# A change to a kernel

A Trainium2 kernel in raw Bass. Each change is traced through the code before it is run; then its result is given, and at the end why.

## The inputs

From the reference program:

~~~python
D_MODEL = 2048
BATCH = 1
SEQ = 512
DEPTH = 2
DEC_BATCH = 1
DEC_SEQ = 64
PAST_LEN = 512
CHUNK = 64
Q_BLOCK = 128
N_A_LAYERS = DEPTH // 2
N_B_LAYERS = DEPTH - N_A_LAYERS
FOX_HEADS = 16
FOX_HEAD_DIM = D_MODEL // FOX_HEADS
FOX_WIDTH = FOX_HEADS * FOX_HEAD_DIM
FOX_IN = 4 * FOX_WIDTH + FOX_HEADS
FOX_FORGET_BIAS = 3.0
MLA_HEADS = 16
Q_LORA_RANK = 512
KV_LORA_RANK = 512
QK_NOPE_DIM = 128
QK_ROPE_DIM = 64
V_HEAD_DIM = 128
MLA_WIDTH = MLA_HEADS * V_HEAD_DIM
MLA_IN = Q_LORA_RANK + MLA_WIDTH
MLA_SCALE = (QK_NOPE_DIM + QK_ROPE_DIM) ** -0.5
FOX_SCALE = FOX_HEAD_DIM ** -0.5
ROPE_THETA = 10000.0
NORM_EPS = 1e-6
NEG_INF = -1e30
kernel_name = 'yoco_fox_mla_streaming_encoder'
~~~

The reference program's inputs, by name, type and shape:

~~~text
x_prompt: float32 [1, 512, 2048]
x_sample: float32 [1, 64, 2048]
cache_fox_k: float32 [1, 1, 512, 16, 128]
cache_fox_v: float32 [1, 1, 512, 16, 128]
cache_fox_logf: float32 [1, 1, 512, 16]
cache_mla_ckv: float32 [1, 512, 512]
cache_mla_krope: float32 [1, 512, 64]
fox_norm_g: float32 [1, 2048]
fox_w_in: float32 [1, 2048, 8208]
fox_b_f: float32 [1, 16]
fox_q_norm_g: float32 [1, 128]
fox_k_norm_g: float32 [1, 128]
fox_w_out: float32 [1, 2048, 2048]
kv_norm_g: float32 [2048]
mla_w_dkv: float32 [2048, 576]
mla_ckv_norm_g: float32 [512]
mla_krope_norm_g: float32 [64]
mla_w_ukv: float32 [512, 16, 256]
mla_knope_norm_g: float32 [128]
mla_norm_g: float32 [1, 2048]
mla_w_in: float32 [1, 2048, 2560]
mla_qa_norm_g: float32 [1, 512]
mla_w_uq: float32 [1, 512, 16, 192]
mla_qnope_norm_g: float32 [1, 128]
mla_qrope_norm_g: float32 [1, 64]
mla_w_out: float32 [1, 2048, 2048]
~~~

## The kernel

This version passes the check below. Parts that the changes do not touch are left out, as marked.

~~~python
from contextlib import ExitStack
import numpy as np
import concourse.bass as bass
from concourse import mybir
F32 = mybir.dt.float32
F32R = mybir.dt.float32r
BF16 = mybir.dt.bfloat16
ALU = mybir.AluOpType
ACT = mybir.ActivationFunctionType
AX = mybir.AxisListType
P = 128
D_MODEL, SEQ, NEW, PAST = 2048, 512, 64, 512
HEADS, HD = 16, 128
# ... lines 14 to 21 left out
NT = SEQ // P
TT = NT + 1
SM = NT
KT = D_MODEL // P
LT = LAT // P
UK = 2
RAW_FOX = 2
# ... lines 29 to 32 left out
    def __init__(self, sem, per=1, unit=1, credit=0):
        self.sem, self.per, self.unit, self.credit = sem, per, unit, credit
    def grant(self, eng):
        eng.sem_inc(self.sem, self.credit * self.unit)
    def wait(self, eng, step, k):
        v = (step * self.per + k + self.credit) * self.unit
        if not isinstance(v, int) or v > 0:
            eng.wait_ge(self.sem, v)
# ... lines 41 to 44 left out
        return eng.matmul(out, x, ident, start=True, stop=True)
    return eng.transpose(out, x, ident)
def steps(eng, n, body):
# ... lines 48 to 55 left out
        self.nc, self.ctx, self.dram = nc, ctx, dram
# ... lines 57 to 60 left out
        self.W = self.Y + 40960
        self.bank = [ctx.enter_context(nc.psum_tensor(f"bank{b}", [P, 512], F32)) for b in range(8)]
        self.used = []
# ... lines 64 to 75 left out
    def sem(self, name, per=1, unit=1, credit=0):
# ... lines 77 to 88 left out
class Gemm:
    def __init__(self, c, tag, src, steps_, units, kk, n, raw, act, gain, place, slots=2, wplace=None):
        self.slots = slots
        self.c, self.src, self.steps, self.units, self.kk, self.n, self.raws = c, src, steps_, units, kk, n, raw
        self.hi, self.lo, self.smp = act
        self.gain = gain
        assert units % raw == 0 or raw >= units * steps_
        self.raw = [place(f"{tag}_raw{i}", [P, kk, n]) for i in range(raw)]
# ... lines 97 to 101 left out
        self.w_lo = c.sem(f"{tag}_w_lo", units)
        self.used = c.sem(f"{tag}_used", units)
        self.done = c.sem(f"{tag}_done", NT)
    def load(self, eng, h, u):
        self.w_lo.wait(eng, h, u - self.raws + 1)
        eng.dma_start(self.raw[u % self.raws][:], self.src[h, u]).then_inc(self.arrived[u % self.raws].sem, 16)
    def make_hi(self, eng, h, u):
        self.arrived[u % self.raws].wait(eng, h, u // self.raws + 1)
        self.used.wait(eng, h, u - self.slots + 1)
        raw, hi = self.raw[u % self.raws], self.whi[u % self.slots]
        if self.gain is None:
            op = eng.activation(hi[:], raw[:], ACT.Copy)
        else:
            for k in range(self.kk):
                K = u * self.kk + k
                op = eng.activation(hi[:, k, :], raw[:, k, :], ACT.Copy, scale=self.gain[:, K:K + 1])
        op.then_inc(self.w_hi.sem, 1)
    def make_lo(self, eng, h, u):
        self.w_hi.wait(eng, h, u + 1)
        raw, hi, lo = self.raw[u % self.raws], self.whi[u % self.slots], self.wlo[u % self.slots]
        hi32 = hi[:].bitcast(F32)
        if self.gain is None:
            op = eng.tensor_tensor(lo[:], raw[:], hi32, ALU.subtract)
        else:
            for k in range(self.kk):
                K = u * self.kk + k
                op = eng.scalar_tensor_tensor(lo[:, k, :], raw[:, k, :], self.gain[:, K:K + 1], hi32[:, k, :],
                                              ALU.mult, ALU.subtract)
        op.then_inc(self.w_lo.sem, 1)
    def multiply(self, eng, h, u, t):
        out = self.c.bank[t][:, 0:self.n]
        whi, wlo = self.whi[u % self.slots], self.wlo[u % self.slots]
        first, last = u == 0, u == self.units - 1
        for k in range(self.kk):
            K = u * self.kk + k
            if t < SM:
                a_hi, a_lo = self.hi[:, K, t * P:(t + 1) * P], self.lo[:, K, t * P:(t + 1) * P]
                pairs = [(a_hi, whi), (a_hi, wlo), (a_lo, whi)]
            else:
                pairs = [(self.smp[:, K, :], whi), (self.smp[:, K, :], wlo)]
            for i, (a, w) in enumerate(pairs):
                op = eng.matmul(out, a, w[:, k, :], start=(first and k == 0 and i == 0),
                                stop=(last and k == self.kk - 1 and i == len(pairs) - 1))
        if t == SM:
            op.then_inc(self.used.sem, 1)
        elif last:
            op.then_inc(self.done.sem, 1)
def three(hi_a, lo_a, hi_b, lo_b):
    return [(hi_a, hi_b), (hi_a, lo_b), (lo_a, hi_b)]
class Transposer:
# ... lines 152 to 154 left out
        self.hi, self.lo, self.smp = act
# ... lines 156 to 158 left out
    def jobs(self):
        out, last = [], {}
# ... lines 161 to 175 left out
    def pe(self, eng, part=slice(None)):
        for i, b, ks, s, prev in self.jobs()[part]:
            if prev is not None:
                eng.wait_ge(self.lo_out.sem, prev + 1)
            for j, k in enumerate(ks):
                if s:
                    op = eng.transpose(self.c.bank[b][:, j * NEW:(j + 1) * NEW],
                                       self.src[0:NEW, SM, k * P:(k + 1) * P], self.ident[0:NEW, 0:NEW])
                else:
                    for t in range(NT):
                        op = eng.transpose(self.c.bank[b][:, t * P:(t + 1) * P],
                                           self.src[:, t, k * P:(k + 1) * P], self.ident[:, :])
            op.then_inc(self.turned.sem, 1)
    def act(self, eng, part=slice(None)):
        for i, b, ks, s, _ in self.jobs()[part]:
            src, hi, lo = self.views(b, ks, s)
            eng.wait_ge(self.turned.sem, i + 1)
            eng.activation(hi, src, ACT.Copy).then_inc(self.hi_out.sem, 1)
    def dve(self, eng, part=slice(None)):
        for i, b, ks, s, _ in self.jobs()[part]:
            src, hi, lo = self.views(b, ks, s)
            eng.wait_ge(self.hi_out.sem, i + 1)
            eng.tensor_tensor(lo, src, hi.bitcast(F32), ALU.subtract).then_inc(self.lo_out.sem, 1)
class Front:
# ... lines 200 to 203 left out
        self.c, self.K = c, K
        self.hi, self.lo, self.smp = K.act
# ... lines 206 to 209 left out
        self.one, self.F, self.nF = (place(f"a_{n}", [HEADS, TIME]) for n in ("one", "F", "nF"))
# ... lines 211 to 231 left out
        K, d = self.K, self.c.dram
# ... lines 233 to 338 left out
    def dve_scan(self, dve):
        z, e, lf, F, one = self.z, self.e, self.lf, self.F, self.one
# ... lines 341 to 372 left out
        I = self.K.ident
# ... lines 374 to 380 left out
class Consts:
    def __init__(self, c):
# ... lines 383 to 398 left out
        self.o_fox = c.at("o_fox", [HD, HEADS, SEQ + NEW], F32, c.Y)
        self.act = (c.at("x_hi", [P, KT, SEQ], F32R, c.X), c.at("x_lo", [P, KT, SEQ], F32R, c.X + 32768),
                    c.at("x_smp", [P, KT, 2 * NEW], F32R, c.X + 65536))
class FoxHead:
# ... lines 403 to 412 stand in the diff
# ... lines 413 to 448 left out
        self.v_hi, self.v_lo = s("b_v_hi"), s("b_v_lo")
        self.tanh, self.gated, self.scaled = s("b_tanh"), s("b_gated"), s("b_scaled")
# ... lines 451 to 456 left out
# ... lines 457 to 462 stand in the diff
    def _nth(self, name):
        i = self.jobs[name][1]
        return i % 3, i // 3 + 1
    def wait_ready(self, eng, g, name):
        b, k = self._nth(name)
        self.ready[b].wait(eng, g, k)
# ... lines 469 to 471 left out
    def wait_out_of(self, eng, g, name):
        b, k = self._nth(name)
        self.free[b].wait(eng, g, k)
# ... lines 475 to 478 left out
    def split_views(self, name):
# ... lines 480 to 491 left out
        if name[0] == "p":
            j = int(name[1])
            hi, lo = self.pt[j]
# ... lines 495 to 503 left out
        for src, hi, lo in self.split_views(name):
# ... lines 505 to 512 left out
        for src, hi, lo in self.split_views(name):
# ... lines 514 to 527 left out
        raw = self.raw[0:NEW, SM, :, :].rearrange("p s d -> p (s d)")
# ... lines 529 to 642 left out
        K, b = self.K, self.bank(name)
# ... lines 644 to 648 left out
        elif name in ("q", "k"):
            for t in range(NT):
                op = eng.transpose(b[:, t * P:(t + 1) * P], self.raw[:, t, "qk".index(name), :], K.ident[:, :])
        elif name in ("s0", "s1", "s2", "s3"):
# ... lines 653 to 659 left out
        elif name in ("sa", "sb"):
# ... lines 661 to 699 left out
def block_b(c, K, proj):
# ... lines 701 to 703 left out
    G = Gemm(c, "b", d["w_fox"], HEADS, KT // UK, UK, 512, RAW_FOX, act, K.g_fox, place)
    H = FoxHead(c, K, place)
    A = Front(c, K, H, place.cur[0])
    o_all = K.o_fox
    U, R = G.units, G.raws
    cached = "cache_k"
    zero = H.zero
    with nc.Block() as block:
        @block.sync
        def _(sp):
            def body(h, last, g):
                for u in range(U):
# ... lines 716 to 718 left out
                    if g is not None and u == 0:
# ... lines 720 to 722 left out
                        sp.dma_start(d["out_fv"][g][0:NEW, SM, :], H.raw[0:NEW, SM, 2, :]).then_inc(H.out.sem, 16)
# ... lines 724 to 730 stand in the diff
                        H.ck_lo.wait(sp, g, 1)
                        H.v_lo.wait(sp, g, 1)
# ... lines 733 to 746 left out
            body(0, False, None)
# ... lines 748 to 758 stand in the diff
            pool.memset(H.ss[:], 1.0).then_inc(zero.sem, 1)
# ... lines 760 to 782 left out
        def _(act_):
            def body(h, last, g):
                for s in range(5 * U):
# ... lines 786 to 791 left out
                    if g is None:
# ... lines 793 to 798 left out
                        if s == 26:
                            A.act_logits(act_)
# ... lines 801 to 810 stand in the diff
                            H.act_split(act_, g, cached)
                        if s == 3:
# ... lines 813 to 819 stand in the diff
                                elif name == "sb":
                                    H.act_exp(act_, g, "sa")
                                    H.act_exp(act_, g, "sb")
# ... lines 823 to 826 left out
                                elif name == "on":
# ... lines 828 to 833 stand in the diff
                            act_.wait_ge(A.root.sem, 1)
                        if t == 0 and g is not None:
                            H.v_lo.wait(act_, g, 1)
                            H.gated.wait(act_, g, 1)
# ... lines 838 to 849 left out
            H.wait_out_of(act_, HEADS - 2, "ont")
            body(None, True, HEADS - 1)
        @block.vector
        def _(dve):
# ... lines 854 to 856 left out
            def body(h, last, g):
                for s in range(5 * U):
# ... lines 859 to 866 left out
                    if g is None:
# ... lines 868 to 871 left out
                        if s == 26:
                            A.dve_rows(dve)
                            A.dve_logits(dve)
# ... lines 875 to 884 stand in the diff
                            H.dve_split(dve, g, cached)
                        if s == 2:
                            H.dve_norm(dve, g)
                        if s == 4:
# ... lines 889 to 895 stand in the diff
                                elif name[0] == "s":
# ... lines 897 to 905 stand in the diff
            A.dve_x(dve, 0)
            dve.wait_ge(A.gain_in.sem, 17)
            G.make_lo(dve, 0, 0)
# ... lines 909 to 915 left out
        def _(pe):
            def body(h, last, g):
                for s in range(5 * U):
                    u, t = s // 5, s % 5
                    if h is not None:
                        if t == 0:
                            G.w_lo.wait(pe, h, u + 1)
# ... lines 923 to 929 left out
                        G.multiply(pe, h, u, t)
                        if g is None and t == SM:
                            for v in A.FORGET.get(u, ()):
                                A.pe_forget(pe, v)
                            if u == 4:
# ... lines 935 to 941 stand in the diff
                            else:
# ... lines 943 to 949 stand in the diff
# ... lines 950 to 954 left out
class OutProj:
    def __init__(self, c, K, tag, w, o, act, resid, base, finish, raw, lead):
        self.c, self.o, self.act, self.resid, self.lead = c, o, act, resid, lead
        self.ahead = None
        place = c.packer(base)
        self.G = Gemm(c, tag, w, D_MODEL // 512, KT // UK, UK, 512, raw, act, None, place)
        self.res = [place(f"{tag}_res{i}", [P, TT, 512]) for i in range(2)]
        self.tmp = place(f"{tag}_tmp", [NEW, 512])
        self.hi_o, self.lo_o = c.sem(f"{tag}_hi_o"), c.sem(f"{tag}_lo_o")
        self.res_in = [c.sem(f"{tag}_res_in{i}", 2, 16) for i in range(2)]
        self.moved, self.summed, self.rows_out = c.sem(f"{tag}_moved"), c.sem(f"{tag}_summed"), c.sem(f"{tag}_rows_out", TT)
        self.finish = finish(c, K, tag, place, self.rows_out)
    def load_next(self, sp, n, u):
        m = n * self.G.units + u + self.G.raws
        if m < self.G.steps * self.G.units:
            self.G.load(sp, m // self.G.units, m % self.G.units)
    def split_hi(self, act_, u):
        hi, _, smp = self.act
        k = slice(u * UK, (u + 1) * UK)
# ... lines 974 to 979 stand in the diff
        dve.wait_ge(self.hi_o.sem, u + 1)
        dve.tensor_tensor(lo[:, k, :], self.o[:, k, 0:SEQ], hi[:, k, :].bitcast(F32), ALU.subtract)
        dve.tensor_tensor(smp[:, k, NEW:2 * NEW], self.o[:, k, SEQ:SEQ + NEW], smp[:, k, 0:NEW].bitcast(F32),
                          ALU.subtract).then_inc(self.lo_o.sem, 1)
        self.G.make_lo(dve, 0, u)
    def multiply(self, pe, u, t):
# ... lines 986 to 992 stand in the diff
        U, N = G.units, G.steps
        left = [range(self.lead if n == 0 else 0, U) for n in range(N)]
# ... lines 995 to 1010 stand in the diff
                        if self.ahead and n == N - 1 and u == 4:
                            for m in range(2):
                                self.ahead.load(sp, 0, m)
# ... lines 1014 to 1021 stand in the diff
                F.pool(pool)
            @block.scalar
            def _(act_):
                for n in range(N):
                    for u in left[n]:
                        if n == 0:
                            self.split_hi(act_, u)
                        elif u:
                            G.make_hi(act_, n, u)
                        if n == N - 1 and u:
                            F.act_unit(act_, u - 1)
# ... lines 1033 to 1046 stand in the diff
                    for u in left[n]:
                        if n == 0:
                            self.split_lo(dve, u)
                        elif u:
                            G.make_lo(dve, n, u)
# ... lines 1052 to 1058 stand in the diff
                    F.dve_ready(dve, n)
                    for t in range(NT):
                        G.done.wait(dve, n, t + 1)
                        dve.tensor_tensor(F.dst(n, t), c.bank[t][:, :], res[n % 2][:, t, :], ALU.add).then_inc(rows_out.sem, 1)
                    moved.wait(dve, n, 1)
# ... lines 1064 to 1070 stand in the diff
                    for u in left[n]:
                        for t in range(TT):
                            if n == 0:
                                self.multiply(pe, u, t)
                                continue
                            if t == 0:
                                G.w_lo.wait(pe, n, u + 1)
                            if u == 0:
                                rows_out.wait(pe, n - 1, t + 1)
# ... lines 1080 to 1086 stand in the diff
        self.x1 = c.at("x1", [P, TT, D_MODEL], F32, c.Y)
# ... lines 1088 to 1090 left out
        self.T = Transposer(c, "c", self.x1, K.act, K.ident, KT, banks=(5, 6), smp_banks=(7,))
# ... lines 1092 to 1096 left out
    def sp_step(self, sp, n):
        self.rows_out.wait(sp, n, TT)
# ... lines 1099 to 1103 left out
    def pool(self, pool):
# ... lines 1105 to 1111 stand in the diff
        pool.tensor_tensor(self.ss2[:], self.ss4[:, :, 0:2], self.ss4[:, :, 2:4], ALU.add).then_inc(self.total.sem, 1)
        pool.wait_ge(self.total.sem, 1)
        pool.tensor_tensor(self.ss[:], self.ss2[:, :, 0], self.ss2[:, :, 1], ALU.add).then_inc(self.total.sem, 1)
        pool.wait_ge(self.total.sem, 2)
        pool.tensor_scalar(self.ss[:], self.ss[:], 1.0 / D_MODEL, EPS, ALU.mult, ALU.add).then_inc(self.total.sem, 1)
        pool.wait_ge(self.total.sem, 3)
        pool.tensor_tensor(K.rstd1[:], self.ss[:], self.half[:], ALU.pow).then_inc(self.total.sem, 1)
        pool.wait_ge(self.total.sem, 4)
        pool.tensor_scalar(K.half_rstd1[:], K.rstd1[:], 0.5, None, ALU.mult).then_inc(self.total.sem, 1)
    def act_step(self, act_, n):
        if n == 0:
            act_.wait_ge(self.init.sem, 2)
        for t in range(TT):
            self.rows_out.wait(act_, n, t + 1)
            if n:
                self.squared.wait(act_, n - 1, t + 1)
            act_.activation(self.sq[0:rows(t), t, :], self.x1[0:rows(t), t, n * 512:(n + 1) * 512], ACT.Square,
                            accum_out=self.ss4[0:rows(t), t, n:n + 1]).then_inc(self.squared.sem, 1)
    def part(self, u):
        a = 5 * (u // 2)
        return slice(0, 0) if u >= 6 else slice(a + 2, a + 5) if u % 2 else slice(a, a + 2)
    def act_unit(self, act_, u):
        self.T.act(act_, self.part(u))
    def dve_unit(self, dve, u):
# ... lines 1136 to 1150 stand in the diff
        self.y = [place(f"y{i}", [P, TT, 512]) for i in range(2)]
# ... lines 1152 to 1160 left out
    def sp_step(self, sp, n):
        self.rows_out.wait(sp, n, TT)
        for q, t in ((P, slice(0, NT)), (NEW, slice(SM, TT))):
            sp.dma_start(self.c.dram["out_y"][0:q, t, n * 512:(n + 1) * 512], self.y[n % 2][0:q, t, :]).then_inc(self.stored.sem, 16)
# ... lines 1165 to 1168 left out
            self.stored.wait(dve, n - 2, 2)
# ... lines 1170 to 1176 stand in the diff
        self.c = (y("c_hi", [P, LT, SEQ], F32R), y("c_lo", [P, LT, SEQ], F32R), y("c_smp", [P, LT, 2 * NEW], F32R))
# ... lines 1178 to 1191 left out
    H = ROPE // 2
# ... lines 1193 to 1201 left out
def block_de(c, K, S, fin, Gd, Gf):
# ... lines 1203 to 1206 left out
    Gm = Gemm(c, "m", d["w_mla"], 5, KT // UK, UK, 512, 2, K.act, K.g_mla, place, wplace=wide)
# ... lines 1208 to 1213 left out
    U, N = KT // UK, HEADS // 2
    place = c.packer(S.late_at + 13824)
    raw = place("d_raw", [P, TT, LAT + ROPE])
# ... lines 1217 to 1243 left out
    th, gated = s("d_tanh", TT), s("d_gated", TT)
# ... lines 1245 to 1249 left out
    e_out = s("e_out", 2, 16, credit=1)
# ... lines 1251 to 1256 stand in the diff
    def store_gate(sp, g):
        gated.wait(sp, g, TT)
        for n, t in ((P, slice(0, NT)), (NEW, slice(SM, TT))):
# ... lines 1260 to 1297 left out
        dve.tensor_tensor(flat(q[:])[:, :, 0:HD], v[:, :, 0:HD], wide_to(e_rstd[:, 0:M], HD), ALU.mult).then_inc(sc.sem, 1)
# ... lines 1299 to 1316 stand in the diff
# ... lines 1317 to 1328 left out
                    if (G, n, u) == (Ge, 6, 0):
                        Gm.w_lo.wait(sp, 4, U)
# ... lines 1331 to 1336 left out
            tail.sp = finish
# ... lines 1338 to 1344 stand in the diff
            pool.wait_ge(init.sem, 3)
# ... lines 1346 to 1353 left out
            pool.wait_ge(Tq.lo_out.sem, len(Tq.jobs()))
# ... lines 1355 to 1374 left out
                rotate_queries(pool, N - 1)
# ... lines 1376 to 1382 stand in the diff
                    if n < 2:
# ... lines 1384 to 1386 left out
                    for t in range(NT):
                        G.done.wait(act_, n, t + 1)
                        act_.activation(x[:, :, t, :], c.bank[t][:, 0:2 * BR].rearrange("p (h d) -> p h d", h=2),
                                        ACT.Copy).then_inc(e_took.sem, 1)
                    G.used.wait(act_, n, G.units)
                    act_.activation(x[0:NEW, :, SM, :], c.bank[SM][NEW:2 * NEW, 0:2 * BR].rearrange("p (h d) -> p h d", h=2),
                                    ACT.Copy).then_inc(e_took_lo.sem, 1)
                elif G is Gd or n == 0:
# ... lines 1395 to 1404 left out
                    G.used.wait(act_, n, U)
                    act_.activation(raw[0:NEW, SM, a:a + w], c.bank[SM][NEW:2 * NEW, 0:w], ACT.Copy).then_inc(took_lo.sem, 1)
                else:
# ... lines 1408 to 1414 left out
                    G.used.wait(act_, n, U)
                    if g:
                        gated.wait(act_, g - 1, TT)
                    act_.activation(lat_lo[:], c.bank[SM][NEW:2 * NEW, :], ACT.Copy).then_inc(g_lo.sem, 1)
                    g_sum.wait(act_, g, 1)
# ... lines 1420 to 1427 stand in the diff
                        took_smp.wait(act_, n + 1, 1)
                        w = LAT + ROPE if n == 0 else LAT
                        act_.activation(sq[:, :, 0:w], raw[:, :, 0:w], ACT.Square).then_inc(sqd.sem, 1)
                    if (G, n, u) == (Gm, 0, 3):
                        act_.wait_ge(loads.sem, 16 * n_loads)
                        act_.activation(S.kr[0][0:ROPE, SEQ:SEQ + PAST], pkr[:], ACT.Copy)
                        act_.activation(S.kr[0][ROPE:, SEQ:SEQ + PAST], pkr[:], ACT.Copy).then_inc(past_hi.sem, 1)
# ... lines 1435 to 1447 left out
                    if (G, n, u) == (Ge, 7, 0):
                        act_.wait_ge(pc_in.sem, 16)
                        Gm.used.wait(act_, 4, U)
                        act_.activation(S.pc[0][:], pc[:], ACT.Copy).then_inc(past_hi.sem, 1)
# ... lines 1452 to 1458 left out
        def _(dve):
            e_out.grant(dve)
            def take(G, n):
# ... lines 1462 to 1474 left out
                else:
                    g = n - 1
                    for t in range(NT):
                        th.wait(dve, g, t + 1)
                        y = gate[:, t, :]
                        dve.scalar_tensor_tensor(y, y, 1.0, c.bank[t][:, :], ALU.add, ALU.mult).then_inc(gated.sem, 1)
# ... lines 1481 to 1483 left out
# ... lines 1484 to 1491 stand in the diff
                        if n == 0:
# ... lines 1493 to 1511 left out
                    if (G, n, u) == (Gm, 0, 4):
                        dve.wait_ge(init.sem, 3)
                        dve.wait_ge(past_hi.sem, 1)
                        dve.tensor_tensor(S.kr[1][0:ROPE, SEQ:SEQ + PAST], pkr[:], S.kr[0][0:ROPE, SEQ:SEQ + PAST].bitcast(F32),
                                          ALU.subtract).then_inc(past_lo.sem, 1)
                    if (G, n, u) == (Gm, 0, 6):
# ... lines 1518 to 1521 left out
                        dve.tensor_tensor(S.kr[1][0:ROPE, SEQ + PAST:], c.bank[6][0:ROPE, 0:NEW],
                                          S.kr[0][0:ROPE, SEQ + PAST:].bitcast(F32), ALU.subtract).then_inc(kr_lo.sem, 1)
# ... lines 1524 to 1531 left out
                    if (G, n, u) == (Ge, 7, 0):
                        dve.wait_ge(past_hi.sem, 2)
                        dve.tensor_tensor(S.pc[1][:], pc[:], S.pc[0][:].bitcast(F32), ALU.subtract).then_inc(past_lo.sem, 1)
# ... lines 1535 to 1545 left out
        @block.tensor
# ... lines 1547 to 1553 stand in the diff
                    for t in range(TT):
                        if u == 0 and last is Ge:
                            e_took.wait(pe, m, t + 1) if t < SM else e_took_smp.wait(pe, m, 1)
                        elif u == 0 and last is Gm and m:
                            gated.wait(pe, m - 1, t + 1)
# ... lines 1559 to 1561 left out
                    if (G, n, u) == (Gm, 0, 5):
                        pe.wait_ge(normed.sem, 1)
                        Tc.pe(pe)
                        pe.wait_ge(Tc.lo_out.sem, len(Tc.jobs()))
# ... lines 1566 to 1575 left out
class MlaHead:
# ... lines 1577 to 1583 left out
        self.c, self.K, self.S = c, K, S
        self.G = G
# ... lines 1586 to 1627 left out
        self.v_lo = s("f_v_lo", TT)
# ... lines 1629 to 1640 left out
    def wait_ready(self, eng, g, name):
        b, k = self.job(name)
        self.ready[b].wait(eng, g, k)
# ... lines 1644 to 1652 left out
    def wait_out_of(self, eng, g, name):
        b, k = self.job(name)
        self.free[b].wait(eng, g, k)
# ... lines 1656 to 1659 left out
    def split_views(self, name):
# ... lines 1661 to 1664 left out
        if name in full:
            hi, lo = full[name]
# ... lines 1667 to 1678 left out
        hi, lo = self.pt[j]
        a = j * P - self.first[j]
        return [(b[:, j * P:], hi[:, a:], lo[:, a:])]
    def pe_tile(self, eng, h, tau):
        S, G = self.S, self.G
# ... lines 1684 to 1690 left out
        for k in range(LT):
            if tau < 2 * NT:
                hi, lo = (S.c[0], S.c[1]) if tau < NT else S.pc
# ... lines 1694 to 1704 left out
        K, S, b = self.K, self.S, self.bank(name)
# ... lines 1706 to 1710 left out
        I = K.ident
# ... lines 1712 to 1721 left out
        elif name in ("kp", "ka"):
# ... lines 1723 to 1725 left out
        elif name in ("s0", "s1", "s2", "s3"):
# ... lines 1727 to 1733 left out
        elif name in ("sa", "sb"):
# ... lines 1735 to 1773 left out
        elif name in self.SPLITS:
# ... lines 1775 to 1829 left out
        elif name in ("sa", "sb"):
# ... lines 1831 to 1887 left out
    def dve_values(self, eng, h, b):
        self.v_hi.wait(eng, h, b + 1)
        if b < NT:
            src = self.c.bank[b][:, :].rearrange("p (t n) -> p t n", t=2)[:, :, HD:]
            hi, lo = self.v[:, 2 * b:2 * b + 2, 0, :], self.v[:, 2 * b:2 * b + 2, 1, :]
        else:
            src, hi, lo = self.kv_new[:, HD:], self.v[0:NEW, 2 * NT, 0, :], self.v[0:NEW, 2 * NT, 1, :]
        eng.tensor_tensor(lo, src, hi.bitcast(F32), ALU.subtract).then_inc(self.v_lo.sem, 1)
def block_f(c, K, S, G, tail):
# ... lines 1897 to 1899 left out
    H = MlaHead(c, K, S, G, xplace)
    assert xplace.cur[0] <= c.Y, (xplace.cur[0], c.Y)
    started = lambda g: not isinstance(g, int) or g > 0
    with nc.Block() as block:
        @block.sync
        def _(sp):
# ... lines 1906 to 1927 left out
        def _(pool):
# ... lines 1929 to 1941 left out
        def _(act_):
# ... lines 1943 to 1975 left out
        def _(dve):
# ... lines 1977 to 2011 left out
        def _(pe):
# ... lines 2013 to 2026 left out
def block_g(c, K, o):
    place = c.packer(c.X + 36864)
    act = (place("g_ohi", [P, KT, SEQ], F32R), place("g_olo", [P, KT, SEQ], F32R), place("g_osmp", [P, KT, 2 * NEW], F32R))
    OutProj(c, K, "g", c.dram["w_out2"], o, act, c.dram["x1"], place.cur[0], FinishG, raw=4, lead=0).block()
def program(nc, dram):
# ... lines 2032 to 2038 stand in the diff
        S = Shared(c)
        Gd = Gemm(c, "d", dram["w_dkv"], 2, KT // UK, UK, 288, 2, K.act, K.g_kv, c.packer(S.late_at))
        proj.ahead = Gd
        proj.block()
        c.release_old()
        Gf = Gemm(c, "f", dram["w_ukv"], HEADS, 1, LT, 2 * HD, 1, (None, None, None), None, c.packer(S.gate_at), slots=1)
        Gf.used = Gf.done
# ... lines 2046 to 2094 left out
OUTS = {
# ... lines 2096 to 2102 left out
SCRATCH = {
# ... lines 2104 to 2111 left out
def kernel(**inputs):
# ... lines 2113 to 2116 left out
    dram = {n: nc.dram_tensor(n, list(v.shape), F32, kind="ExternalInput").ap() for n, v in arrays.items()}
    dram.update({n: nc.dram_tensor(n, s, F32, kind="ExternalOutput").ap() for n, s in OUTS.items()})
    dram.update({n: nc.dram_tensor(n, s, F32, kind="Internal").ap() for n, s in SCRATCH.items()})
# ... lines 2120 to 2128 left out
~~~

## The check

Each version is built for the chip and then run in the instruction-level simulator with its race detector on. The run must end, and the outputs must be finite and agree with the reference within bounds. A version can fail by a data race, a semaphore race, a deadlock, NaN or inf, wrong values, a read of memory that it has not written, or a refusal by the build. The simulator fills memory that was never written with NaN and refuses most reads of bytes that still belong to an earlier tile. The race detector takes semaphore waits and drains, with what follows from them, as order. Queue order serves between TensorE's matmuls and transposes, except in the row-tile case below; on another engine it does not order a compute instruction's write after an earlier compute instruction's read, whatever the distance. It also counts as data races, when nothing orders them, two engines on one PSUM bank and 32-partition quadrant, reads included; two matmuls from different row tiles of one tiling mode into one bank and quadrant; and two Pool instructions in which different Q7 cores both read or both write the same 16 partitions, the cores being counted from each operand's start partition. A wait on an engine's compute instruction covers its earlier compute instructions. Most reads of SBUF or PSUM bytes last written under another tensor's name are refused, padding included.

## Change 1, to the kernel above

~~~diff
--- before.py
+++ after.py
@@ -403,10 +403,12 @@
     NAMES = ["new_qk", "q", "k", "s3", "s2", "s1", "s0", "sa", "sb", "p0", "p1", "p2", "p3", "pn", "g", "o", "on",
              "ont"]
     SLOTS = [9, 9, 9, 13, 15, 17, 19, 21, 22, 27, 27, 27, 30, 30, 30, 33, 35, 38]
+    LAST = [9, 9, 9, 13, 15, 16, 17, 18, 19, 23, 23, 23, 26, 26, 26, 29, 30, 33]
     SPLITS = ["cache_k", "new_qk", "q", "k", "p0", "p1", "p2", "p3", "pn"]
     def __init__(self, c, K, place):
         self.c, self.K = c, K
         self.jobs = {n: (s, i) for i, (n, s) in enumerate(zip(self.NAMES, self.SLOTS))}
+        self.slots = {False: dict(zip(self.NAMES, self.SLOTS)), True: dict(zip(self.NAMES, self.LAST))}
         self.raw = place("b_raw", [P, TT, 4, HD])
         self.qk2 = place("b_qk2", [P, TT, 2, HD])
         self.ss, self.rstd, self.half = place("b_ss", [P, 2 * TT]), place("b_rstd", [P, 2 * TT]), place("b_half", [P, 2 * TT])
@@ -457,6 +459,7 @@
         self.ck_in, self.cv_in = s("b_ck_in", 1, 16), s("b_cv_in", 1, 16)
         self.out = s("b_out", 4, 16)
         self.zero = s("b_zero")
+        self.o_out = s("b_o_out")
         self.warm = place("b_warm", [P, 1])
     def bank(self, name):
         return self.c.bank[5 + self.jobs[name][1] % 3]
@@ -724,7 +727,7 @@
                         H.normed.wait(sp, g, 1)
                         sp.dma_start(d["out_fk"][g][:, 0:NT, :], H.raw[:, 0:NT, 1, :]).then_inc(H.out.sem, 16)
                         sp.dma_start(d["out_fk"][g][0:NEW, SM, :], H.raw[0:NEW, SM, 1, :]).then_inc(H.out.sem, 16)
-                    if h is None and u < proj.lead:
+                    if h is None:
                         proj.load_next(sp, 0, u)
                 if h is not None:
                     if g is not None:
@@ -748,11 +751,15 @@
             with sp.Fori(1, HEADS - 1) as h:
                 body(h, False, h - 1)
             body(HEADS - 1, True, HEADS - 2)
-            G.w_lo.wait(sp, HEADS - 1, U)
             for u in range(proj.G.raws):
+                G.w_lo.wait(sp, HEADS - 1, U - proj.G.raws + u + 1)
                 proj.G.load(sp, 0, u)
             body(None, True, HEADS - 1)
             sp.wait_ge(H.out.sem, HEADS * 4 * 16)
+            H.v_lo.wait(sp, HEADS - 1, 1)
+            H.gated.wait(sp, HEADS - 1, 1)
+            H.wait_ready(sp, HEADS - 1, "k")
+            proj.load_res(sp, 0)
             sp.wait_ge(A.out.sem, 32)
         @block.gpsimd
         def _(pool):
@@ -801,10 +808,13 @@
                             A.act_soft(act_)
                         if s == 31:
                             act_.activation(H.warm[:], K.one_col[:], ACT.Tanh)
-                    if h is None and s == 0:
+                    if h is not None and last and s == 5 * (U - 1):
+                        G.used.wait(act_, h, U - 1)
                         proj.split_hi(act_, 0)
-                    if h is None and s % 5 == 1 and s // 5 + 1 < proj.lead:
+                    if h is None and s % 5 == 1 and s // 5 + 1 < U - 1:
                         proj.split_hi(act_, s // 5 + 1)
+                    if h is None and s == 5 * (U - 2) + 1:
+                        proj.G.make_hi(act_, 0, U - 1)
                     if g is not None:
                         if s == 0:
                             H.act_squares(act_, g)
@@ -813,7 +823,7 @@
                             H.act_values(act_, g)
                         if s == 4:
                             H.act_tanh(act_, g)
-                        for name, (slot, _) in H.jobs.items():
+                        for name, slot in H.slots[h is None].items():
                             if slot + 1 == s:
                                 if name in H.SPLITS:
                                     H.act_split(act_, g, name)
@@ -828,6 +838,13 @@
                                     H.act_new_out_lo(act_, g)
                                 elif name == "ont":
                                     H.act_new_out(act_, g, o_all)
+                                if name == "o" and h is None:
+                                    act_.wait_ge(H.o_out.sem, 1)
+                                    proj.split_rows_hi(act_, U - 1)
+                                if name == "ont" and h is None:
+                                    H.wait_out_of(act_, g, name)
+                                    proj.split_new_hi(act_, U - 1)
+                                    proj.G.make_hi(act_, 1, 0)
                     if h is not None and s >= 5 * (U - 1) + 1:
                         t = s - 5 * (U - 1) - 1
                         if t == 0 and g is None:
@@ -875,10 +892,12 @@
                             A.dve_soft(dve)
                         if s == 31:
                             A.dve_scan(dve)
-                    if h is None and s == 0:
+                    if h is not None and last and s == 5 * (U - 1):
                         proj.split_lo(dve, 0)
-                    if h is None and s % 5 == 1 and s // 5 + 1 < proj.lead:
+                    if h is None and s % 5 == 1 and s // 5 + 1 < U - 1:
                         proj.split_lo(dve, s // 5 + 1)
+                    if h is None and s == 5 * (U - 2) + 1:
+                        proj.G.make_lo(dve, 0, U - 1)
                     if g is not None:
                         if s == 0:
                             H.dve_sums(dve, g)
@@ -889,7 +908,7 @@
                             H.dve_values(dve, g)
                         if s == 5:
                             H.dve_gate(dve, g)
-                        for name, (slot, _) in H.jobs.items():
+                        for name, slot in H.slots[h is None].items():
                             if slot + 1 == s:
                                 if name in H.SPLITS:
                                     H.dve_split(dve, g, name)
@@ -897,9 +916,16 @@
                                     H.dve_max(dve, g, name)
                                 elif name == "o":
                                     H.dve_o(dve, g, o_all)
+                                    if h is None:
+                                        H.wait_out_of(dve, g, "o")
+                                        dve.sem_inc(H.o_out.sem, 1)
+                                        proj.split_rows_lo(dve, U - 1)
                                 elif name == "on":
                                     H.dve_new_out(dve, g)
-                        if s == H.jobs["sb"][0] + 3:
+                                elif name == "ont" and h is None:
+                                    proj.split_new_lo(dve, U - 1)
+                                    proj.G.make_lo(dve, 1, 0)
+                        if s == H.slots[h is None]["sb"] + 3:
                             H.dve_scale_gate(dve, g)
                 if h is not None:
                     H.dve_take(dve, h)
@@ -935,7 +961,7 @@
                                 A.pe_sums(pe)
                         if g is None and (u, t) == (5, 2):
                             A.pe_rows(pe)
-                    elif u < proj.lead:
+                    else:
                         if u == 0:
                             if t < SM:
                                 H.took.wait(pe, g, t + 1)
@@ -943,7 +969,7 @@
                                 H.took_smp.wait(pe, g, 1)
                         proj.multiply(pe, u, t)
                     if g is not None:
-                        for name, (slot, _) in H.jobs.items():
+                        for name, slot in H.slots[h is None].items():
                             if slot == s:
                                 H.pe_job(pe, g, name)
             body(0, False, None)
@@ -974,6 +1000,23 @@
         act_.activation(hi[:, k, :], self.o[:, k, 0:SEQ], ACT.Copy)
         act_.activation(smp[:, k, 0:NEW], self.o[:, k, SEQ:SEQ + NEW], ACT.Copy).then_inc(self.hi_o.sem, 1)
         self.G.make_hi(act_, 0, u)
+    def split_rows_hi(self, act_, u):
+        k = slice(u * UK, (u + 1) * UK)
+        act_.activation(self.act[0][:, k, :], self.o[:, k, 0:SEQ], ACT.Copy).then_inc(self.hi_o.sem, 1)
+    def split_new_hi(self, act_, u):
+        k = slice(u * UK, (u + 1) * UK)
+        act_.activation(self.act[2][:, k, 0:NEW], self.o[:, k, SEQ:SEQ + NEW], ACT.Copy).then_inc(self.hi_o.sem, 1)
+    def split_rows_lo(self, dve, u):
+        hi, lo, _ = self.act
+        k = slice(u * UK, (u + 1) * UK)
+        dve.wait_ge(self.hi_o.sem, u + 1)
+        dve.tensor_tensor(lo[:, k, :], self.o[:, k, 0:SEQ], hi[:, k, :].bitcast(F32), ALU.subtract).then_inc(self.lo_o.sem, 1)
+    def split_new_lo(self, dve, u):
+        smp = self.act[2]
+        k = slice(u * UK, (u + 1) * UK)
+        dve.wait_ge(self.hi_o.sem, u + 2)
+        dve.tensor_tensor(smp[:, k, NEW:2 * NEW], self.o[:, k, SEQ:SEQ + NEW], smp[:, k, 0:NEW].bitcast(F32),
+                          ALU.subtract).then_inc(self.lo_o.sem, 1)
     def split_lo(self, dve, u):
         hi, lo, smp = self.act
         k = slice(u * UK, (u + 1) * UK)
@@ -986,7 +1029,15 @@
         if t == 0:
             self.G.w_lo.wait(pe, 0, u + 1)
             pe.wait_ge(self.lo_o.sem, u + 1)
+        if t == SM and self.lead and u == self.G.units - 1:
+            pe.wait_ge(self.lo_o.sem, u + 2)
         self.G.multiply(pe, 0, u, t)
+    def load_res(self, sp, n):
+        if n >= 2:
+            self.rows_out.wait(sp, n - 2, TT)
+        for q, t in ((P, slice(0, NT)), (NEW, slice(SM, TT))):
+            sp.dma_start(self.res[n % 2][0:q, t, :],
+                         self.resid[0:q, t, n * 512:(n + 1) * 512]).then_inc(self.res_in[n % 2].sem, 16)
     def block(self):
         c, G, F, res, tmp = self.c, self.G, self.finish, self.res, self.tmp
         moved, summed, rows_out, res_in = self.moved, self.summed, self.rows_out, self.res_in
@@ -995,16 +1046,11 @@
         with c.nc.Block() as block:
             @block.sync
             def _(sp):
-                def load_res(n):
-                    if n >= 2:
-                        rows_out.wait(sp, n - 2, TT)
-                    for q, t in ((P, slice(0, NT)), (NEW, slice(SM, TT))):
-                        sp.dma_start(res[n % 2][0:q, t, :], self.resid[0:q, t, n * 512:(n + 1) * 512]).then_inc(res_in[n % 2].sem, 16)
                 if not self.lead:
                     for u in range(G.raws):
                         G.load(sp, 0, u)
-                load_res(0)
-                load_res(1)
+                    self.load_res(sp, 0)
+                self.load_res(sp, 1)
                 for n in range(N):
                     for u in left[n]:
                         self.load_next(sp, n, u)
@@ -1014,8 +1060,13 @@
                         if u == 1 and n >= 1:
                             F.sp_step(sp, n - 1)
                             if n + 1 < N:
-                                load_res(n + 1)
+                                self.load_res(sp, n + 1)
+                if self.ahead:
+                    self.ahead.load(sp, 0, 2)
                 F.sp_step(sp, N - 1)
+                if self.ahead:
+                    for u in range(3, self.ahead.units):
+                        self.ahead.load(sp, 0, u)
                 F.sp_tail(sp)
             @block.gpsimd
             def _(pool):
@@ -1033,14 +1084,15 @@
                         if u == 2 and n:
                             F.act_step(act_, n - 1)
                     if n + 1 < N:
-                        G.make_hi(act_, n + 1, 0)
+                        if left[n]:
+                            G.make_hi(act_, n + 1, 0)
                     elif self.ahead:
                         self.ahead.make_hi(act_, 0, 0)
                     G.used.wait(act_, n, U)
                     if n:
                         rows_out.wait(act_, n - 1, TT)
                     act_.activation(tmp[:], c.bank[SM][NEW:2 * NEW, :], ACT.Copy).then_inc(moved.sem, 1)
-                F.act_tail(act_)
+                F.act_tail(act_, self.ahead)
             @block.vector
             def _(dve):
                 for n in range(N):
@@ -1052,7 +1104,8 @@
                         if n == N - 1 and u:
                             F.dve_unit(dve, u - 1)
                     if n + 1 < N:
-                        G.make_lo(dve, n + 1, 0)
+                        if left[n]:
+                            G.make_lo(dve, n + 1, 0)
                     elif self.ahead:
                         self.ahead.make_lo(dve, 0, 0)
                     res_in[n % 2].wait(dve, n // 2, 2)
@@ -1064,7 +1117,7 @@
                     dve.tensor_tensor(tmp[:], tmp[:], res[n % 2][0:NEW, SM, :], ALU.add).then_inc(summed.sem, 1)
                     summed.wait(dve, n, 1)
                     dve.tensor_tensor(F.dst(n, SM), c.bank[SM][0:NEW, :], tmp[:], ALU.add).then_inc(rows_out.sem, 1)
-                F.dve_tail(dve)
+                F.dve_tail(dve, self.ahead)
             @block.tensor
             def _(pe):
                 for n in range(N):
@@ -1080,7 +1133,7 @@
                             G.multiply(pe, n, u, t)
                         if n == N - 1:
                             F.pe_unit(pe, u)
-                F.pe_tail(pe)
+                F.pe_tail(pe, self.ahead)
 class FinishC:
     def __init__(self, c, K, tag, place, rows_out):
         self.c, self.K, self.rows_out = c, K, rows_out
@@ -1105,7 +1158,6 @@
         self.c.clear_old(pool)
         pool.memset(self.ss4[:], 1.0).then_inc(self.init.sem, 1)
         pool.memset(self.half[:], -0.5).then_inc(self.init.sem, 1)
-    def pool_rstd(self, pool):
         K = self.K
         pool.wait_ge(self.init.sem, 2)
         pool.wait_ge(self.squared.sem, 4 * TT)
@@ -1136,15 +1188,28 @@
         self.T.dve(dve, self.part(u))
     def pe_unit(self, pe, u):
         self.T.pe(pe, self.part(u))
-    def act_tail(self, act_):
-        self.T.act(act_, slice(15, None))
+    BEHIND = {1: slice(15, 17), 2: slice(17, 19), 3: slice(19, 20)}
+    EARLY = 6
+    def act_tail(self, act_, ahead):
+        for u in range(1, self.EARLY + 1):
+            ahead.make_hi(act_, 0, u)
+            self.T.act(act_, self.BEHIND.get(u - 1, slice(0, 0)))
+            if u == 4:
+                self.act_step(act_, 3)
     def dve_ready(self, dve, n):
         pass
-    def dve_tail(self, dve):
-        self.T.dve(dve, slice(15, None))
-    def pe_tail(self, pe):
-        pe.wait_ge(self.rows_out.sem, 4 * TT)
-        self.T.pe(pe, slice(15, None))
+    def dve_tail(self, dve, ahead):
+        for u in range(1, self.EARLY + 1):
+            ahead.make_lo(dve, 0, u)
+            self.T.dve(dve, self.BEHIND.get(u - 1, slice(0, 0)))
+    def pe_tail(self, pe, ahead):
+        for u in range(self.EARLY):
+            ahead.w_lo.wait(pe, 0, u + 1)
+            for t in range(TT):
+                if u == 0:
+                    self.rows_out.wait(pe, 3, t + 1)
+                ahead.multiply(pe, 0, u, t)
+            self.T.pe(pe, self.BEHIND.get(u, slice(0, 0)))
 class FinishG:
     def __init__(self, c, K, tag, place, rows_out):
         self.c, self.rows_out = c, rows_out
@@ -1170,7 +1235,7 @@
     def pool(self, pool):
         pass
     act_step = lambda self, eng, n: None
-    act_tail = dve_tail = pe_tail = lambda self, eng: None
+    act_tail = dve_tail = pe_tail = lambda self, eng, ahead: None
 class Shared:
     def __init__(self, c):
         y = c.packer(c.Y)
@@ -1251,6 +1316,7 @@
     N_INIT = 10
     seq = [(Gd, 0), (Gd, 1), (Gm, 0), (Gm, 1), (Ge, 0), (Ge, 1), (Gm, 2), (Ge, 2), (Ge, 3), (Gm, 3), (Ge, 4), (Ge, 5),
            (Gm, 4), (Ge, 6), (Ge, 7)]
+    left = lambda G, n: range(fin.EARLY if (G, n) == (Gd, 0) else 0, G.units)
     n_loads = 8
     tail = Tail()
     tail.gates_stored = g_out
@@ -1299,18 +1365,19 @@
     with nc.Block() as block:
         @block.sync
         def _(sp):
+            Gd.load(sp, 1, 0)
             sp.wait_ge(fin.stored.sem, 8 * 16)
             sp.wait_ge(fin.squared.sem, 4 * TT)
-            for u in range(2):
-                Gm.load(sp, 0, u)
             for dst, name in ((S.g_ckv, "g_ckv"), (S.gkr, "g_kr"), (S.gqr, "g_qr"), (S.gkn, "g_kn"), (S.gqn, "g_qn"),
                               (S.cos, "cos"), (S.sin, "sin"), (pkr, "cache_kr")):
                 sp.dma_start(dst[:], d[name]).then_inc(loads.sem, 16)
             for G, n in seq:
-                for u in range(G.units):
+                for u in left(G, n):
                     m = n * G.units + u + G.raws
-                    if m < G.steps * G.units:
+                    if m < G.steps * G.units and (G, m) != (Gd, G.units):
                         G.load(sp, m // G.units, m % G.units)
+                    if G is Gd and n == 1 and u < 2:
+                        Gm.load(sp, 0, u)
                     if (G, n, u) == (Gm, 0, 4):
                         sp.wait_ge(normed.sem, 1)
                         sp.dma_start(d["out_ckv"][:, 0:NT, :], raw[:, 0:NT, 0:LAT]).then_inc(out.sem, 16)
@@ -1338,7 +1405,6 @@
         @block.gpsimd
         def _(pool):
             done.grant(pool)
-            fin.pool_rstd(pool)
             pool.memset(raw[:, SM, :], 0.0).then_inc(init.sem, 1)
             pool.memset(half[:], -0.5).then_inc(init.sem, 1)
             pool.memset(S.kr[1][:].bitcast(F32), 0.0).then_inc(init.sem, 1)
@@ -1376,7 +1442,6 @@
             tail.pool = finish
         @block.scalar
         def _(act_):
-            fin.act_step(act_, 3)
             def take(G, n):
                 if G is Ge:
                     x = e_raw[n % 2]
@@ -1420,8 +1485,8 @@
                     act_.activation(gate[0:NEW, SM, :], lat_lo[:], ACT.Tanh,
                                     scale=K.half_rstd1[0:NEW, SM:TT]).then_inc(th.sem, 1)
             for j, (G, n) in enumerate(seq):
-                for u in range(G.units):
-                    if u:
+                for u in left(G, n):
+                    if u > left(G, n).start:
                         G.make_hi(act_, n, u)
                     if G is Gm and n < 2 and u == 1:
                         took.wait(act_, n + 1, NT)
@@ -1484,8 +1549,8 @@
                     y = gate[0:NEW, SM, :]
                     dve.scalar_tensor_tensor(y, y, 1.0, lat_lo[:], ALU.add, ALU.mult).then_inc(gated.sem, 1)
             for j, (G, n) in enumerate(seq):
-                for u in range(G.units):
-                    if u:
+                for u in left(G, n):
+                    if u > left(G, n).start:
                         G.make_lo(dve, n, u)
                     if G is Gm and n < 2 and u == 2:
                         sqd.wait(dve, n, 1)
@@ -1547,7 +1612,7 @@
         def _(pe):
             for j, (G, n) in enumerate(seq):
                 last, m = seq[j - 1] if j else (None, 0)
-                for u in range(G.units):
+                for u in left(G, n):
                     G.w_lo.wait(pe, n, u + 1)
                     if (G, n, u) == (Ge, 0, 0):
                         pe.wait_ge(Tq.lo_out.sem, len(Tq.jobs()))
@@ -2032,7 +2097,7 @@
     with ExitStack() as ctx:
         c = Core(nc, ctx, dram)
         K = Consts(c)
-        proj = OutProj(c, K, "c", dram["w_out1"], K.o_fox, K.act, dram["x"], c.W, FinishC, raw=RAW_FOX, lead=KT // UK - 1)
+        proj = OutProj(c, K, "c", dram["w_out1"], K.o_fox, K.act, dram["x"], c.W, FinishC, raw=RAW_FOX, lead=KT // UK)
         c.used = []
         block_b(c, K, proj)
         c.old = c.used
~~~

### Trace

1. Hunks in order.
- `FoxHead`: `LAST` slots, `slots` dict, semaphore `b_o_out`.
- sync, block b: `load_next` for every `u`; loads of `proj.G.raw[0..1]` one wait each; `load_res(0)` at the end.
- scalar/vector, block b: `split_hi/lo(0)` at step 35 of head 15; units 1..6 at 1..26; weights of unit 7 at 31; rows and new rows of unit 7 after `o` and `ont`; weights (1,0).
- tensor, block b: `multiply` for all 8 units, banks 0..4.
- `OutProj`: four split helpers, extra `lo_o` wait, `load_res` method, guards, `ahead` passed to the tails.
- `FinishC`: rstd inside `pool`; tails interleave `Gd` units 0..5 with jobs 15..19. `FinishG`: signature.
- `block_de`: `left`, load order, removal of `pool_rstd` and `act_step(3)`. `program`: `lead` = 8.

2. First loads of `proj`. With U = 8 and raws = 2, sync waits for `G.w_lo` values 7 and 8 of head 15. Unit 6 is the last user of `b_raw0`, unit 7 of `b_raw1`. Both Gemms place two raws, then hi and lo slots of [P,2,512], so from one base they coincide. The lo pass waits for the hi pass, so both readers are finished. The base of block b's packer is left out.

3. Is `split_hi(0)` at step 35 too early? It writes `x_hi`, `x_smp` of K 0,1 and `whi[0]`. `G.used.wait(act_, h, U - 1)` requires units 0..6 of head 15. K 0,1 belong to unit 0 and slot 0 to unit 6. Vector writes `x_lo` and `wlo[0]` only after `hi_o` 1 and `w_hi`, which follow that wait. It reads heads 0 and 1, finished many heads ago. Closed by the `used` wait.

4. Can step 35 hang? The scalar engine needs raw 0, loaded after sync's `body(15, True, 14)`. Its printed waits (`normed`, `ck_lo`, `v_lo` of head 14) are met early in the same body. The PE reaches used 7 at step 34. Lines 733 to 746 are left out.

5. Loads during `body(None)`. m = u + 2 gives units 2..7, then (1,0) and (1,1). Load (1,0) waits w_lo 8-1 = 7, load (1,1) waits 8. Block c continues with n = 1, m = 8+u+2 from 10. No unit is skipped or doubled.

6. Units in `body(None)`. Scalar steps 1,6,...,26 split units 1..6; at 31 `s // 5 + 1` is 7 and `< U - 1` fails, while `s == 31` makes weights 7, waiting used 6 (PE step 29). `hi_o` and `lo_o` stand at 7 after unit 6. `split_rows_hi` makes hi_o 8, and vector waits u+1 = 8; lo_o becomes 8. `split_new_hi` makes 9, vector waits u+2 = 9; lo_o becomes 9. The PE at (7,0) waits 8, at (7,4) waits 9. Counts agree.

7. Does the scalar engine read head 15 before it is written? Vector runs `dve_o`, waits for its own completion through `wait_out_of(dve, g, "o")`, then increments `o_out`; scalar waits for 1. For new rows scalar writes them itself and waits `wait_out_of(act_, g, name)`. Head 14's last new rows are covered by the kept `wait_out_of(act_, HEADS - 2, "ont")`. Those waits close it.

8. `LAST` and the three banks. Bank 5 has new_qk 9, s3 13, s0 17, p0 23, p3 26, o 29; bank 6 has q 9, s2 15, sa 18, p1 23, pn 26, on 30; bank 7 has k 9, s1 16, sb 19, p2 23, g 26, ont 33. Each predecessor is evacuated at slot+1, except sa at 20 with sb; all precede the next user. `dve_scale_gate` moves to 22, before g at 26. The name order and bank indices are unchanged, so the `free` counts keep their values.

9. A cycle around unit 7? Vector at 30 does `o`, needing PE step 29. PE step 35 needs lo_o 8 (vector 30) and w_lo 8 (vector 31). Scalar at 34 needs `ont` (PE 33) and used 7 for weights (1,0), from PE (6,4) at 34, which waits on nothing later. PE (7,4) at 39 needs vector 34. No cycle.

10. `load_res(0)` in block b. Offsets: 6 x 4096 = 24576, then `res0` of 10240 bytes; `b_raw` [P,5,4,128] is also 10240 bytes at that place. Sync first waits for all `H.out` stores, `v_lo`, `gated` and ready of `k`, which covers the PE's q and new_qk. Could job g still transpose `raw`? The kept take path waits `v_lo` and `gated`, not `scaled`, before overwriting `raw`, which points to a separate gate buffer; the deciding lines are left out. Load increments give `res_in[0]` 32, and vector waits (0*2+2)*16 = 32.

11. Block c, n = 0. `left[0]` is range(8,8), false, so weights (1,0) are not made again. The PE at (1,0) waits w_lo 9, made in block b, then `rows_out` of each bank. x1 overwrites `o_fox`, whose splits are all in block b. For block G `lead` is 0, so behaviour is as before, and `load_res(0)` and `load_res(1)` are both issued.

12. The `Gd` part of the tail. PE waits `rows_out.wait(pe, 3, t + 1)` before bank t. Does `multiply` of K 0..11 see finished activations? Vector did jobs 0..14 before its n = 3 additions, so the first rows_out wait covers every lo, and through vector's hi_out waits every hi. Units 0..5 read exactly K 0..11. The same waits cover vector's bank reads and, through `moved`, scalar's bank 4 read.

13. Tail progress. Scalar u = 2 needs used 1; u = 6 needs used 5; the PE has those after units 0 and 4. Jobs 15,16 come after PE unit 1, handled at scalar/vector u = 2; PE unit 2 needs w_lo 3, made in the same vector trip before those jobs. Jobs 17,18 need lo_out of earlier jobs, also vector u = 2. Job 19 follows unit 3 and is handled at u = 4. Sync's load 2 needs w_lo 1, load 7 needs w_lo 6; the tail reaches 7. x1 columns of K 12..15 are complete after the five rows_out waits. No cycle.

14. New slot bytes: `whi[1]`, `wlo[1]` of `Gd` are now written in block c. Six slots of 2304 are 13824, the offset of `d_raw`. With hi slots and lo slots placed in turn, the bytes already written there reach either side of `whi[1]` and up to `wlo[1]`; `late_at` itself is left out.

15. rstd in block c. The pool waits init 2 and squared 20; `act_step(3)` at tail u = 4 supplies the last 5. Each pool step after the first waits on `total`. Its operands are SBUF, legal for GpSimd.

16. `block_de`. Loads 0..7 of (Gd,0) are issued in block c; (1,0) at the head of de waits w_lo 7, satisfied. u = 6 gives m = 8, skipped; u = 7 gives m = 9, waiting w_lo 8. Weights: unit 6 made in c, unit 7 in de. Gm loads 0,1 come before `Gm.make_hi(0,0)` and after the `stored` wait.

17. Removed order: finishing (Gd,0) formerly needed loads issued after `fin.stored`. Now `take(Gd, 0)` is no longer behind the wait on `fin.stored`. The old pool stream memset `raw` after only `squared`, with no `stored` wait, and `d_raw` lies above `Gd` slots that were loaded while x1 was live. So it does not appear to touch x1. Gd step 1 still needs load (1,1), issued after `stored`.

18. Weighing. Counts, banks and slots agree everywhere printed. The riskiest access is the `res0` load over `b_raw`, closed by `H.wait_ready(sp, HEADS - 1, "k")` with `gated` and `v_lo`. Residual doubt lies in left-out placements and the semaphore total. The forecast is a pass.

Verdict before the run: it passes the check (chance of passing: 77 in 100).

### Result

The version passed the check. It also gave the right result on a Trainium2 chip.

## Why change 1 passed

A near version failed with a data race:

~~~text
RaceCondition: Single-core race (core 0)
READ(o_fox_62) without proper synchronization with prior op WRITE(o_fox_62) which is Activation instruction #823, but this READ is only synchronized with Activation instructions through #822.
Prior Instruction I-920 : ACT Activation wait:S[b_ready2]>=96 out=[dt.float32@o_fox_62_set+9152:[[9216, 128], [1, 64]]] in=[dt.float32@bank7_set:[[512, 128], [1, 64]], 0, 1, 0] func=ActivationFunctionType.Copy  update:S[b_free2]++1
[cut]
~~~

From that version to this one:

~~~diff
--- before.py
+++ after.py
@@ -843,4 +843,5 @@
                                     proj.split_rows_hi(act_, U - 1)
                                 if name == "ont" and h is None:
+                                    H.wait_out_of(act_, g, name)
                                     proj.split_new_hi(act_, U - 1)
                                     proj.G.make_hi(act_, 1, 0)
~~~

The easiest place to break is head 15's last output, `ont`. The scalar engine copies bank 7 into `o_fox` in `act_new_out`, and `split_new_hi(act_, U - 1)` then reads those columns on the same engine. `H.wait_out_of(act_, g, name)` stands between them and waits for the copy's own completion increment. In the near version exactly this line is absent.

Its message names the write: an Activation out of bank 7 into `o_fox` at element 9152 = 15 * 576 + 512, the 64 new rows of head 15, ending in `b_free2`++1. Its wait, `b_ready2`>=96, is 16 heads times 6 bank-7 jobs. The read is ordered only through #822, one short of #823. The reader is not named in the printed part; likely it is `split_new_hi`. `split_new_lo` waits for `hi_o`, incremented by a later Activation, and that covers #823.

The rule comes from the message and the check: queue order on the scalar engine does not order a read after its own earlier write. The Trainium skill's VectorE page reports stale same-engine reads without a semaphore, with a ScalarE accumulator case among them. The near version on a chip: not run. The row half is protected by the vector engine's `H.wait_out_of(dve, g, "o")` before it increments `o_out`.

The trace in hindsight. The forecast was right. Step 7 decided it: it asked whether head 15 is read before it is written, and it closed the new rows with `wait_out_of(act_, g, name)`, the very line the near version lacks. Step 18 ranked the `res0` load over `b_raw` as riskier; no printed run tests that. Steps 2, 4, 10 and 14 leaned on left-out lines for the packer base, sync lines, gate buffer and `late_at`; step 17 ended on a guess that `raw` misses `x1`. The pass settles these for the check, with no race or hang found, though it does not show the placements themselves. The near version ties its fault to one wait only.

To carry over. When a change makes the scalar engine read, in its next instruction, a tile it has just written itself, look for a wait that covers that write's completion, or an explicit drain, between the two, since queue order alone does not count.
